# A change to a kernel

A Trainium2 kernel in raw Bass. Each change is traced through the code before it is run; then its result is given, and at the end why.

## The inputs

From the reference program:

~~~python
D_MODEL = 2048
BATCH = 1
SEQ = 256
DEPTH = 1
CHUNK = 64
MIX_WIDTH = D_MODEL
RWKV_WIDTH = MIX_WIDTH // 2
RWKV_HEAD = 64
RWKV_HEADS = RWKV_WIDTH // RWKV_HEAD
DECAY_LORA = max(32, int(round(1.8 * RWKV_WIDTH ** 0.5 / 32)) * 32)
ICL_LORA = max(32, int(round(1.8 * RWKV_WIDTH ** 0.5 / 32)) * 32)
GATE_LORA = max(32, int(round(0.6 * RWKV_WIDTH ** 0.8 / 32)) * 32)
DECAY_SCALE = math.exp(-0.5)
GN_EPS = 64e-5
SWA_WIDTH = MIX_WIDTH - RWKV_WIDTH
SWA_HEAD = 64
SWA_Q_HEADS = SWA_WIDTH // SWA_HEAD
SWA_KV_HEADS = 4
SWA_GROUP = SWA_Q_HEADS // SWA_KV_HEADS
WINDOW = 128
WINDOW_CHUNKS = WINDOW // CHUNK
ROPE_THETA = 500000.0
ROT_DIM = SWA_HEAD // 4
NEG_INF = -1e30
MEM_LEN = 256
X_HEADS = 4
X_HEAD = D_MODEL // X_HEADS
D_FF = int(round(8 * D_MODEL / 3 / 256)) * 256
CONV_WIDTH = 3
RMS_EPS = 1e-6
N_RWKV_IN = 3 * RWKV_WIDTH + DECAY_LORA + ICL_LORA + GATE_LORA
N_SWA_IN = (SWA_Q_HEADS + 2 * SWA_KV_HEADS) * SWA_HEAD
N_IN = N_RWKV_IN + N_SWA_IN
~~~

The reference program's inputs, by name, type and shape:

~~~text
x: float32 [1, 256, 2048]
mem: float32 [1, 256, 2048]
positions: int32 [1, 256]
norm_mix_pre: float32 [1, 2048]
norm_mix_post: float32 [1, 2048]
w_in: float32 [1, 2048, 4896]
shift_mu: float32 [1, 3360]
w0: float32 [1, 1024]
w_lora_up: float32 [1, 64, 1024]
a0: float32 [1, 1024]
a_lora_up: float32 [1, 64, 1024]
g_lora_up: float32 [1, 160, 1024]
k_k: float32 [1, 1024]
k_a: float32 [1, 1024]
r_k: float32 [1, 16, 64]
ln_x_w: float32 [1, 1024]
ln_x_b: float32 [1, 1024]
attn_sinks: float32 [1, 16]
w_out: float32 [1, 2048, 2048]
norm_cross_pre: float32 [1, 2048]
norm_cross_post: float32 [1, 2048]
mem_norm: float32 [2048]
wq_x: float32 [1, 2048, 2048]
wk_x: float32 [1, 2048, 2048]
wv_x: float32 [1, 2048, 2048]
wo_x: float32 [1, 2048, 2048]
norm_ffn_pre: float32 [1, 2048]
norm_ffn_post: float32 [1, 2048]
w_up: float32 [1, 2048, 10752]
conv_w: float32 [1, 3, 5376]
conv_b: float32 [1, 5376]
w_down: float32 [1, 5376, 2048]
~~~

## The kernel

This version passes the check below. Parts that the changes do not touch are left out, as marked.

~~~python
import math
import concourse.bass as bass
from concourse import mybir
from contextlib import ExitStack
F32, F32R, I32 = mybir.dt.float32, mybir.dt.float32r, mybir.dt.int32
ALU, ACT, AX = mybir.AluOpType, mybir.ActivationFunctionType, mybir.AxisListType
D, SEQ, MEM, P = 2048, 256, 256, 128
KT = D // P
TT = SEQ // P
CH = 64
NCH = SEQ // CH
RW, HD = 1024, 64
# ... lines 13 to 17 left out
XHEADS, XHD = 4, 512
DECAY_SCALE = math.exp(-0.5)
GN_EPS, RMS_EPS = 64e-5, 1e-6
# ... lines 21 to 23 left out
B_SWA, B_LORA, B_RKV, B_WK, B_WV, B_OUT, B_WQ, B_WO, B_UP, B_DOWN = 0, 3, 4, 10, 14, 18, 22, 26, 30, 51
N_UP, N_DOWN = 21, 4
# ... lines 26 to 31 stand in the diff
    return COLS if B_LORA <= g < B_WV or B_WQ <= g < B_WO or B_UP <= g < B_DOWN else ROWS
# ... lines 33 to 39 stand in the diff
    yield from [("rope",), H, H, H, ("swa_kT",), ("swa_qT", 0), H, H]
# ... lines 41 to 46 left out
def rwkv_steps():
    H = HERE
    yield from [("uv_zero", 0)]
    for G in range(4):
# ... lines 51 to 90 left out
def weave(steps, hus):
    hus = list(hus)
    out = [hus.pop(0) if s == HERE else s for s in steps]
    return out, hus
# ... lines 95 to 102 left out
    return out + hus[done:]
# ... lines 104 to 121 stand in the diff
            cross += spread(jobs, half_units(B_WQ + h + 1, B_WQ + h + 2))
# ... lines 123 to 129 stand in the diff
        for s in part:
# ... lines 131 to 137 left out
def build(nc, a, out):
    mix_steps, cross_steps, ffn_steps = schedule()
    ctx = ExitStack()
    with ctx:
        base = 16640
        def sb(name, shape, dt, at):
            return nc.alloc_sbuf_tensor_at(name, [P] + list(shape), dt, offset=base + at)
# ... lines 145 to 158 left out
        colA, colB, colC = const("colA", [P]), const("colB", [P]), const("colC", [P])
        ident, hones = const("ident", [P]), const("hones", [P])
# ... lines 161 to 166 left out
        ssq = const("ssq", [TT, 4])
        stat = const("stat", [8, TT])
        soft = const("soft", [6, 4])
        assert at[0] <= 106496, at
        R = 106496
        feat = sb("feat", [32, SEQ], F32, R)
        y_T = feat[:, 0:KT]
        junk = sb("junk", [D], F32, R + 16384)
        slot_at = [R + 32768 + 2048 * i for i in range(4)]
        lora = sb("lora", [3, SEQ], F32, R + 40960)
        lora_w = sb("lora_w", [3, 2 * P], F32, R + 44032)
        stage = sb("stage", [2, 4, SEQ + 1], F32, R + 47104)
        fill_tmp = sb("fill_tmp", [2, 4, SEQ], F32, R + 47104)
        pack = sb("pack", [3, P], F32, R + 47104)
        pos_i = sb("pos_i", [P], I32, R + 47104 + 1536)
        ang = sb("ang", [6, TT, 8], F32, R + 47104 + 2048)
        S = R + 55360
        rows0 = sb("rows0", [TT, D], F32, S)
        zq = sb("zq", [TT, 24, HD], F32, S + 16384)
# ... lines 186 to 189 left out
        rope = sb("rope", [4, 20, 8], F32, S + 40960)
# ... lines 191 to 197 left out
        decay, rate, kk, inv_norm, cum, exp_neg, k_new, y_grp, bonus0, bonus1 = (
            sb(name, [2, SEQ], F32, o) for name, o in zip(
                ("decay", "rate", "kk", "inv_norm", "cum", "exp_neg", "k_new", "y_grp", "bonus0", "bonus1"), slot_at))
        bonus = [bonus0, bonus1]
        y_sq, rstd, bonus_v, gate_g = decay, rate, kk, exp_neg
# ... lines 203 to 210 left out
        y_rows = sb("y_rows", [TT, D], F32, R + 16384)
        x_res = sb("x_res", [TT, D], F32, R + 32768)
        kx = sb("kx", [KT, MEM], F32, R + 49152)
        vx = sb("vx", [TT, 4, 512], F32, R + 65536)
        g_post = sb("g_post", [D], F32, R + 81920)
# ... lines 216 to 220 left out
        F = R + 86016
# ... lines 222 to 226 left out
        y_fin = sb("y_fin", [TT, D], F32, 65536)
        x_fin = sb("x_fin", [TT, D], F32, 81920)
        g_fin = sb("g_fin", [D], F32, F)
        acc = [ctx.enter_context(nc.psum_tensor(f"acc{i}", [P, 1024], F32)) for i in range(2)]
# ... lines 231 to 234 left out
        def S_(name):
            if name not in sems:
                sems[name] = ctx.enter_context(nc.semaphore(name))
            return sems[name]
        raw_loaded = [S_(f"raw_loaded{j}") for j in range(4)]
        rawd_loaded = [S_(f"rawd_loaded{j}") for j in range(RAW_D)]
        hi_ready, lo_ready, used = S_("hi_ready"), S_("lo_ready"), S_("used")
        evac_done = S_("evac_done")
# ... lines 243 to 254 left out
            eng.wait_ge(job_free[n % 2], n // 2 + 1)
# ... lines 256 to 261 stand in the diff
            return js[n % 2]
# ... lines 263 to 265 left out
            return 1 if c % 2 == 0 else 0
# ... lines 267 to 274 stand in the diff
                src[B_SWA + i] = (w_in, N_RWKV + 512 * i, 512)
# ... lines 276 to 295 left out
            with sp.Fori(0, N_UP) as b:
                for j in range(4):
                    sp.wait_ge(lo_ready, (b + B_UP) * HU + (2 * j + 2 - HU))
                    for part in range(2):
                        sp.dma_start(raw[:, j, :, part * 256:part * 256 + 256],
                                     a["w_up"][0, j * 512:(j + 1) * 512, bass.ds(b * 256 + part * DFF, 256)]
# ... lines 302 to 308 stand in the diff
                             a["w_down"][0, k * 256:(k + 1) * 256, bass.ds(b * 512, 512)]
# ... lines 310 to 312 left out
            with sp.Fori(1, N_DOWN) as b:
# ... lines 314 to 332 stand in the diff
            for name, c in (("w0", C_W0), ("a0", C_A0), ("k_k", C_KK), ("k_a", C_KA), ("ln_x_w", C_LNW), ("ln_x_b", C_LNB)):
                vec(name, 8, 0, c)
                n += 1
            pool.dma_start(pack[C_RK:C_RK + 8, 0, :], a["r_k"].rearrange("l (f h) d -> (l f) (h d)", h=2)).then_inc(S_("pack_loaded"), 16)
            pool.dma_start(pack[0:26, 1, :], a["shift_mu"][:, 0:26 * P].rearrange("l (f p) -> (l f) p", p=P)).then_inc(S_("pack_loaded"), 16)
            pool.dma_start(pack[26:27, 1, 0:32], a["shift_mu"][:, 26 * P:26 * P + 32]).then_inc(S_("pack_loaded"), 16)
            vec("conv_b", FT_FF, 1, CB_CB)
# ... lines 340 to 347 stand in the diff
                cnt[0] += 1
                ins.then_inc(marks, 1)
                pool.wait_ge(marks, cnt[0])
# ... lines 351 to 360 stand in the diff
            mark(nc.gpsimd.memset(lvl_t[:], 0.0))
# ... lines 362 to 383 left out
            nc.gpsimd.memset(reset[:].rearrange("p (c t) -> p c t", t=CH)[:, :, 0:1], 0.0).then_inc(S_("masks"), 1)
            produced(pool, "fill", 0, 2)
# ... lines 386 to 392 stand in the diff
                    produced(pool, "lora_wa", G - 1)
# ... lines 394 to 402 left out
            xv = a["x"].rearrange("b (t p) d -> p (b t) d", p=P)
            pool.dma_start(x_res[:], xv).then_inc(S_("xres_loaded"), 16)
            pool.dma_start(g_post[:], a["norm_mix_post"][0].partition_broadcast(P)).then_inc(S_("gpost_loaded"), 16)
# ... lines 406 to 414 stand in the diff
            pool.dma_start(x_fin[:], out.rearrange("b (t p) d -> p (b t) d", p=P)).then_inc(S_("x2_loaded"), 16)
            pool.wait_ge(S_("actl_ready"), N_UP)
            pool.dma_start(g_fin[:], a["norm_ffn_post"][0].partition_broadcast(P)).then_inc(S_("gpost_loaded"), 16)
        @block.scalar
        def _(act):
            A = nc.scalar.activation
            def w_high(q, g, k, n=512, up=False):
                j = k // 2
                if up:
                    act.wait_ge(raw_loaded[j], g * 32 + (32 - 16 * B_UP))
                else:
                    act.wait_ge(raw_loaded[j], g * 16 + 16)
                if not (isinstance(q, int) and q < SLOTS):
                    act.wait_ge(used, q + (1 - SLOTS))
                A(w_hi[:, k % SLOTS, :, 0:n], raw[:, j, 2 * (k % 2):2 * (k % 2) + 2, 0:n], ACT.Copy).then_inc(hi_ready, 1)
            def w_high_down(b, m):
                act.wait_ge(rawd_loaded[m % RAW_D], b * 48 + 16 * (m // RAW_D + 1))
                act.wait_ge(used, b * HD_DOWN + (Q_DOWN - 2 + m))
                A(w_hi[:, m % SLOTS_D], raw_d[:, m % RAW_D], ACT.Copy).then_inc(hi_ready, 1)
            def width(g):
                return 288 if g == B_LORA else 512
# ... lines 436 to 448 stand in the diff
                if g < B_SWA + 2:
                    A(zq[:, :, 8 * g:8 * g + 8, :].rearrange("p t h d -> p t (h d)"),
                      p[:].rearrange("p (t n) -> p t n", t=TT), ACT.Copy).then_inc(evac_done, 1)
# ... lines 452 to 475 left out
                elif B_WQ <= g < B_WO:
                    i = g - B_WQ
# ... lines 478 to 504 stand in the diff
                    g, j = s[1:]
# ... lines 506 to 515 left out
                elif s[0] == "swa_pT":
# ... lines 517 to 520 left out
                    A(prob_T[:, j].rearrange("p h t -> p (h t)"), p[:, 0:512], ACT.Copy).then_inc(job_free[n % 2], 1)
# ... lines 522 to 527 stand in the diff
                    for f in range(2):
# ... lines 529 to 531 left out
                elif what == "lora_g":
                    p = job_wait_full(act, n)
# ... lines 534 to 541 stand in the diff
                    act.wait_ge(S_("cum_ready"), G + 1)
                    A(decay[:], decay[:], ACT.Exp).then_inc(S_("exp_ready"), 1)
                    A(exp_neg[:], cum[:], ACT.Exp, scale=-1.0).then_inc(S_("exp_ready"), 1)
# ... lines 545 to 561 left out
                elif what == "scan_u":
                    p = job_wait_full(act, n)
                    h = half(s[2])
# ... lines 565 to 571 stand in the diff
# ... lines 572 to 575 left out
                    for j in range(TT):
                        last = A(xp[:, h % 2, j], p[:, j * 256:j * 256 + 256], ACT.Exp, bias=stat[:, 6, j:j + 1],
                                 scale=XHD ** -0.5, accum_out=stat[:, 7, j:j + 1])
# ... lines 579 to 587 left out
            def walk(steps):
                for n, *s in steps:
                    if s[0] == "hu":
                        g, k = s[1:]
                        lead(g, k)
# ... lines 593 to 613 stand in the diff
                            act.wait_ge(used, HU * FREE_AT[f])
# ... lines 615 to 618 left out
                        A(x_hi[:, 4 * i:4 * i + 4].rearrange("p f t -> p (f t)"),
                          y_T[:, 4 * i:4 * i + 4].rearrange("p f t -> p (f t)"), ACT.Copy).then_inc(xh_ready, 1)
                    elif s[0].startswith("swa"):
# ... lines 622 to 636 stand in the diff
                        for k in range(HU):
                            g2, k2 = (r, k + 3) if k + 3 < HU else (r + 1, k + 3 - HU)
                            if not (r == 1 and k + 3 >= HU):
                                w_high(b2 * (2 * HU) + ((g0 + g2) * HU + k2), b2 * 2 + (g0 + g2), k2)
                            elif g0 == B_OUT:
                                w_high(b2 * (2 * HU) + ((g0 + g2) * HU + k2), b2 * 2 + (g0 + g2), k2)
                            else:
                                act.wait_ge(raw_loaded[k2 // 2], b2 * (16 * 3) + 16 * (B_WO + 3))
# ... lines 645 to 651 stand in the diff
            walk(cross_steps)
# ... lines 653 to 694 stand in the diff
            V = nc.vector
            chain, counts = [0], {}
            def link(ins):
                chain[0] += 1
                ins.then_inc(S_("dve_chain"), 1)
                dve.wait_ge(S_("dve_chain"), chain[0])
            def give(ins, name):
                counts[name] = counts.get(name, 0) + 1
                ins.then_inc(S_(name), 1)
                dve.wait_ge(S_(name), counts[name])
            def free_job(ins, n):
                ins.then_inc(job_free[n % 2], 1)
                dve.wait_ge(job_free[n % 2], n // 2 + 1)
            def w_low(q, k, n=512):
                dve.wait_ge(hi_ready, q + 1)
                V.tensor_tensor(w_lo[:, k % SLOTS, :, 0:n], raw[:, k // 2, 2 * (k % 2):2 * (k % 2) + 2, 0:n],
                                w_hi[:, k % SLOTS, :, 0:n].bitcast(F32), ALU.subtract).then_inc(lo_ready, 1)
            def w_low_down(b, m):
                dve.wait_ge(hi_ready, b * HD_DOWN + (Q_DOWN + m + 1))
                V.tensor_tensor(w_lo[:, m % SLOTS_D], raw_d[:, m % RAW_D],
# ... lines 715 to 724 stand in the diff
                    dve.wait_ge(xh_ready, 4 * f + i - 1)
                gain = colA[:, G_COL[f] + 4 * i:G_COL[f] + 4 * i + 4].unsqueeze(2)
# ... lines 727 to 733 left out
            def angles():
# ... lines 735 to 770 left out
            def swa(n, s):
# ... lines 772 to 777 left out
                elif s[0] == "swa_scores":
                    g, j = s[1:]
                    consumed(dve, *s)
# ... lines 781 to 786 stand in the diff
                    link(V.tensor_tensor(s4[0].rearrange("p (h f) -> p h f", h=2), s4[0].rearrange("p (h f) -> p h f", h=2), sk, ALU.max))
# ... lines 788 to 814 left out
            def rwkv(n, s):
                what, G = s[0], s[1]
# ... lines 817 to 822 stand in the diff
                    give(V.tensor_tensor(inv_norm[:], kk[:], kk[:], ALU.mult), "kk_sq")
# ... lines 824 to 944 left out
            def lead(g, k):
                g2, k2 = (g, k + 3) if k + 3 < HU else (g + 1, k + 3 - HU)
# ... lines 947 to 955 stand in the diff
                        g, k = s[1:]
# ... lines 957 to 967 stand in the diff
                        dve.wait_ge(S_("trig_ready"), 1)
# ... lines 969 to 974 stand in the diff
                    elif s[0] == "rope":
# ... lines 976 to 978 left out
                    elif s[0].startswith("x_"):
# ... lines 980 to 1022 stand in the diff
# ... lines 1023 to 1039 left out
            def mult_block(i, r):
                dve.wait_ge(S_("gelu_ready"), i + 1)
                V.tensor_tensor(act32[:, r], gelu[:, r], acc[(B_UP + r) % 2][:, 512:1024].rearrange("p (f t) -> p f t", f=2),
                                ALU.mult).then_inc(evac_done, 1)
            def low_block(i, r):
# ... lines 1045 to 1073 stand in the diff
            def products(g, par, k, kind, f, n=512):
# ... lines 1075 to 1081 left out
                for kt in range(2):
                    x = 2 * k + kt
                    first, final = x == 0, x == KT - 1
# ... lines 1085 to 1091 left out
                    else:
                        for c in range(n // P + (n % P > 0)):
                            o = acc[par][:, SEQ * c:SEQ * c + SEQ]
                            cs = slice(P * c, P * c + P)
# ... lines 1096 to 1099 left out
            def begin(n):
                if n >= 2:
                    pe.wait_ge(job_free[n % 2], n // 2)
                return js[n % 2]
            def end(ins, n):
# ... lines 1105 to 1115 stand in the diff
                                           rows[:, t, P * (4 * i + c):P * (4 * i + c) + P], ident[:])
# ... lines 1117 to 1263 left out
            def cross(n, s):
# ... lines 1265 to 1281 left out
                            last = mm(p[:, SEQ * c:SEQ * c + SEQ], vx[:, m, h, P * c:P * c + P], xp_T[:, h % 2, m], m == 0, m == 1)
# ... lines 1283 to 1293 stand in the diff
                    elif s[0] == "hu":
# ... lines 1295 to 1304 left out
            def loop_rows(g0, f):
                with pe.Fori(0, 2) as b2:
                    for r in range(2):
                        for k in range(HU):
                            products(b2 * 2 + (g0 + r), (g0 + r) % 2, k, ROWS, f)
            walk(mix_steps)
            loop_rows(B_OUT, 2)
# ... lines 1312 to 1319 stand in the diff
                        products(i2 * 2 + (B_UP + 1 + r), (B_UP + 1 + r) % 2, k, COLS, None)
            with pe.Fori(0, N_DOWN // 2) as b2:
                for r in range(2):
                    par = (B_DOWN + r) % 2
# ... lines 1324 to 1355 left out
~~~

## The check

Each version is built for the chip and then run in the instruction-level simulator with its race detector on. The run must end, and the outputs must be finite and agree with the reference within bounds. A version can fail by a data race, a semaphore race, a deadlock, NaN or inf, wrong values, a read of memory that it has not written, or a refusal by the build. The simulator fills memory that was never written with NaN and refuses most reads of bytes that still belong to an earlier tile.

## Change 1, to the kernel above

~~~diff
--- before.py
+++ after.py
@@ -26,6 +26,7 @@
 HU = 8
 Q_DOWN = B_DOWN * HU
 HD_DOWN = FT_FF // 2
+AHEAD = 6
 SLOTS, SLOTS_D, RAW_D = 4, 3, 7
 COLS, ROWS = "cols", "rows"
 def kind_of(g):
@@ -33,7 +34,7 @@
 FIRST_OF_FILL = {B_SWA: 0, B_WK: 1, B_OUT: 2, B_WQ: 3, B_WO: 4, B_UP: 5}
 LEVELS = (2, 4, 8, 16, 32)
 HERE = ("hu",)
-NO_JOB = ("hu", "mem_norm", "fill_T", "rope", "uv_zero", "prep_kk", "prep_decay", "prep_k", "prep_bonus",
+NO_JOB = ("hu", "mem_sq", "mem_scale", "angles", "fill_T", "rope", "uv_zero", "prep_kk", "prep_decay", "prep_k", "prep_bonus",
           "prep_kr", "prep_bk", "gn_out")
 def swa_steps():
     H = HERE
@@ -104,18 +105,20 @@
 def half_units(g0, g1):
     return [("hu", g, k) for g in range(g0, g1) for k in range(HU)]
 def schedule():
-    mix = [("params",)] + [("fill", 0, i) for i in range(4)]
-    mix += half_units(B_SWA, B_SWA + 1) + [("mem_norm",)]
-    mix += half_units(B_SWA + 1, B_LORA)
+    H = HERE
+    mix, left = weave([("gain",), ("fill", 0, 0), ("fill", 0, 1), H, ("fill", 0, 2), H, ("fill", 0, 3), H, H, H,
+                       ("mem_sq",), H, H, ("params",), H, ("mem_scale",), H, H, ("angles",)],
+                      half_units(B_SWA, B_LORA))
+    mix += left
     steps, left = weave(swa_steps(), half_units(B_LORA, B_WK))
     mix += steps + left[:-2] + [("prep_kk", 0)] + left[-2:] + [("lora_wa", 0), ("kk_norm", 0)]
-    H = HERE
     steps, left = weave([("fill", 1, 0), ("fill", 1, 1), ("prep_decay", 0), H, ("fill", 1, 2), ("prep_k", 0), H,
                          ("fill", 1, 3), ("prep_bonus", 0), H, ("prep_kr", 0), ("prep_bk", 0), H]
                         + list(rwkv_steps()), half_units(B_WK, B_OUT))
     mix += steps + left
     mix += [("fill_T", 2, i) for i in range(4)]
-    cross = [("fill", 3, i) for i in range(4)] + half_units(B_WQ, B_WQ + 1)
+    cross, left = weave([("fill", 3, 0), ("fill", 3, 1), H, ("fill", 3, 2), H, ("fill", 3, 3)], half_units(B_WQ, B_WQ + 1))
+    cross += left
     for h in range(XHEADS):
         jobs = list(cross_jobs(h))
         if h < XHEADS - 1:
@@ -123,7 +126,8 @@
         else:
             cross += jobs
     cross += [("fill_T", 4, i) for i in range(4)]
-    ffn = [("fill", 5, i) for i in range(4)]
+    ffn, left = weave([("fill", 5, 0), ("fill", 5, 1), H, ("fill", 5, 2), H, ("fill", 5, 3)], half_units(B_UP, B_UP + 1))
+    ffn += left
     n, out = 0, []
     for part in (mix, cross, ffn):
         steps = []
@@ -256,6 +260,7 @@
         G_COL = {0: 0, 1: 16, 3: 32, 5: 48}
         C_W0, C_A0, C_KK, C_KA, C_RK, C_LNW, C_LNB = (64 + 8 * i for i in range(7))
         CB_MU, CB_CB, CB_POS = 0, 27, 96
+        N_PACK = 14
         block = ctx.enter_context(nc.Block())
         def job_wait_full(eng, n):
             eng.wait_ge(job_full[n % 2], n // 2 + 1)
@@ -267,8 +272,10 @@
         @block.sync
         def _(sp):
             xv = a["x"].rearrange("b (t p) d -> p (b t) d", p=P)
-            for j in range(TT):
-                sp.dma_start(rows0[:, j], xv[:, j]).then_inc(S_("x_loaded"), 16)
+            sp.dma_start(rows0[:, 0], xv[:, 0]).then_inc(S_("x_loaded0"), 16)
+            sp.wait_ge(S_("pack_zero"), 1)
+            sp.dma_start(pack[0:KT, 0, :], a["norm_mix_pre"].rearrange("l (f p) -> (l f) p", p=P)).then_inc(S_("gain_loaded"), 16)
+            sp.dma_start(rows0[:, 1], xv[:, 1]).then_inc(S_("x_loaded1"), 16)
             w_in = a["w_in"]
             src = {}
             for i in range(3):
@@ -302,7 +309,7 @@
                                      .rearrange("(k p) n -> p k n", p=P)).then_inc(raw_loaded[j], 16)
             def load_down(b, k, first):
                 if first:
-                    sp.wait_ge(lo_ready, Q_DOWN)
+                    sp.wait_ge(lo_ready, Q_DOWN - HU + 2 * (k // 2) + 2)
                 else:
                     sp.wait_ge(lo_ready, b * HD_DOWN + (Q_DOWN + k - RAW_D + 1))
                 sp.dma_start(raw_d[:, k % RAW_D],
@@ -314,19 +321,24 @@
                 for k in range(HD_DOWN):
                     load_down(b, k, False)
             ov = out.rearrange("b (t p) d -> p (b t) d", p=P)
-            for j in range(TT):
-                sp.wait_ge(S_("result"), j + 1)
-                sp.dma_start(ov[:, j], x_fin[:, j]).then_inc(S_("result_stored"), 16)
-            sp.wait_ge(S_("result_stored"), 16 * TT)
+            for c in range(4):
+                sp.wait_ge(S_("result"), TT * (c + 1))
+                cs = slice(512 * c, 512 * c + 512)
+                sp.dma_start(ov[:, :, cs], x_fin[:, :, cs]).then_inc(S_("result_stored"), 16)
+            sp.wait_ge(S_("result_stored"), 16 * 4)
         @block.gpsimd
         def _(pool):
             nc.gpsimd.memset(pack[:], 0.0).then_inc(S_("pack_zero"), 1)
             pool.wait_ge(S_("pack_zero"), 1)
+            nc.gpsimd.memset(ident[:], 0.0).then_inc(S_("ident_zero"), 1)
+            pool.wait_ge(S_("ident_zero"), 1)
+            nc.gpsimd.affine_select(out=ident[:], in_=ident[:], compare_op=ALU.not_equal, fill=1.0, base=0,
+                                    pattern=[[-1, P]], channel_multiplier=1).then_inc(S_("ident_ready"), 1)
             def vec(name, rows, t, row):
                 pool.dma_start(pack[row:row + rows, t, :],
                                a[name].rearrange("l (f p) -> (l f) p", p=P)).then_inc(S_("pack_loaded"), 16)
-            n = 0
-            for f, name in ((0, "norm_mix_pre"), (3, "norm_cross_pre"), (5, "norm_ffn_pre")):
+            n = 1
+            for f, name in ((3, "norm_cross_pre"), (5, "norm_ffn_pre")):
                 vec(name, 16, 0, G_COL[f])
                 n += 1
             pool.dma_start(pack[16:32, 0, :], a["mem_norm"].rearrange("(f p) -> f p", p=P)).then_inc(S_("pack_loaded"), 16)
@@ -340,8 +352,8 @@
             pool.dma_start(pack[0:3 * FT_FF, 2, :], a["conv_w"].rearrange("l w (f p) -> (l w f) p", p=P)).then_inc(S_("pack_loaded"), 16)
             pool.dma_start(pos_i[96:98, :], a["positions"].rearrange("b (t p) -> (b t) p", p=P)).then_inc(S_("pos_loaded"), 16)
             pool.dma_start(sink[:], a["attn_sinks"].partition_broadcast(P).rearrange("q l n -> q (l n)")).then_inc(S_("sink_loaded"), 16)
-            n += 6
-            assert n * 16 == 15 * 16
+            n += 5
+            assert n == N_PACK
             marks = S_("mask_step")
             cnt = [0]
             def mark(ins):
@@ -351,10 +363,7 @@
             def pick(ap, pattern, op, base_, cm, fill):
                 mark(nc.gpsimd.affine_select(out=ap, in_=ap, compare_op=op, fill=fill, base=base_,
                                              pattern=pattern, channel_multiplier=cm))
-            mark(nc.gpsimd.memset(ident[:], 0.0))
-            pick(ident[:], [[-1, P]], ALU.not_equal, 0, 1, 1.0)
-            S_("masks")
-            nc.gpsimd.memset(hones[:], 0.0).then_inc(S_("ident_ready"), 1)
+            mark(nc.gpsimd.memset(hones[:], 0.0))
             mark(nc.gpsimd.memset(mask_sc[:], 1.0))
             mark(nc.gpsimd.memset(mask_low[:], -1.0))
             mark(nc.gpsimd.memset(lvl_x[:], 0.0))
@@ -386,7 +395,7 @@
             produced(pool, "fill", 0, 3)
             mv = a["mem"].rearrange("b (t p) d -> p (b t) d", p=P)
             for j in range(TT):
-                pool.dma_start(rows0[:, j], mv[:, j]).then_inc(S_("mem_loaded"), 16)
+                pool.dma_start(rows0[:, j], mv[:, j]).then_inc(S_(f"mem_loaded{j}"), 16)
             for G in range(4):
                 c = slice(256 * G, 256 * G + 256)
                 if G:
@@ -406,9 +415,9 @@
             for b in range(4):
                 pool.dma_start(kx[:, 4 * b:4 * b + 4, :], kx_d[b].rearrange("p (f m) -> p f m", f=4)).then_inc(S_("kv_loaded"), 16)
                 pool.dma_start(vx[:, :, b, :], vx_d[b].rearrange("p (t n) -> p t n", t=2)).then_inc(S_("kv_loaded"), 16)
-            pool.wait_ge(S_("xres_ready"), TT)
+            pool.wait_ge(evac_done, B_WQ)
             pool.dma_start(g_post[:], a["norm_cross_post"][0].partition_broadcast(P)).then_inc(S_("gpost_loaded"), 16)
-            pool.wait_ge(S_("xres_ready"), 2 * TT)
+            pool.wait_ge(S_("xres_ready"), 16)
             pool.dma_start(out.rearrange("b (t p) d -> p (b t) d", p=P), x_res[:]).then_inc(S_("x2_stored"), 16)
             pool.wait_ge(S_("x2_stored"), 16)
             pool.wait_ge(used, Q_DOWN)
@@ -436,13 +445,10 @@
             def lead(g, k):
                 g2, k2 = (g, k + 3) if k + 3 < HU else (g + 1, k + 3 - HU)
                 w_high(g2 * HU + k2, g2, k2, width(g2), g2 >= B_UP)
-            def rows_out(dst, b, sq):
-                par = acc[sq]
+            def rows_squares(dst, b, par):
                 for j in range(TT):
-                    A(dst[:, j, bass.ds(b * 512, 512)], par[:, j * 512:j * 512 + 512], ACT.Copy)
-                    last = A(par[:, j * 512:j * 512 + 512], par[:, j * 512:j * 512 + 512], ACT.Square,
-                             accum_out=ssq[:, j, bass.ds(b, 1)])
-                last.then_inc(evac_done, 1)
+                    A(dst[:, j, bass.ds(b * 512, 512)], acc[par][:, j * 512:j * 512 + 512], ACT.Square,
+                      accum_out=ssq[:, j, bass.ds(b, 1)]).then_inc(S_("squared"), 1)
             def evac(g):
                 p = acc[g % 2]
                 act.wait_ge(used, HU * (g + 1))
@@ -478,27 +484,38 @@
                     A(y_T[:, 4 * i:4 * i + 4].rearrange("p f t -> p (f t)"), p[:], ACT.Copy).then_inc(evac_done, 1)
             def nf(g):
                 return 3 if g == B_LORA else 4
-            def stat_sqrt(i, sem):
-                act.wait_ge(S_(sem + "_ms"), 1)
-                A(stat[:, i], stat[:, i], ACT.Sqrt).then_inc(S_(sem + "_rt"), 1)
-            for j in range(TT):
-                act.wait_ge(S_("x_loaded"), 16 * TT)
-                A(junk[:], rows0[:, j], ACT.Square, accum_out=ssq[:, j, 0:1]).then_inc(S_("x_ssq"), 1)
-                act.wait_ge(S_("x_ssq"), j + 1)
-            stat_sqrt(0, "x")
-            for k in range(3):
-                w_high(k, 0, k)
+            def preload(name):
+                nc.scalar.preload_act_table_set(name)
+            logs = [0]
+            def log_exp(t, name):
+                logs[0] += 1
+                A(t, t, ACT.Ln).then_inc(S_("log_ready"), 1)
+                act.wait_ge(S_("log_ready"), logs[0])
+                A(t, t, ACT.Exp, scale=-0.5).then_inc(S_(name), 1)
+            def stat_root(i, name):
+                act.wait_ge(S_(name + "_ms"), 1)
+                log_exp(stat[:, i], name + "_inv")
+            def row_squares(rows, k, name):
+                for j in range(TT):
+                    act.wait_ge(S_(f"{name}_loaded{j}"), 16)
+                    A(junk[:], rows[:, j], ACT.Square, accum_out=ssq[:, j, k:k + 1]).then_inc(S_(name + "_ssq"), 1)
+                    act.wait_ge(S_(name + "_ssq"), j + 1)
+            def scale_rows(dst, src, i, name):
+                act.wait_ge(S_(name + "_inv"), 1)
+                for c in range(4):
+                    A(dst[:, 1, 512 * c:512 * c + 512], src[:, 1, 512 * c:512 * c + 512], ACT.Copy,
+                      scale=stat[:, i, 1:2]).then_inc(S_(name + "_rows1"), 1)
+            preload("natural_log_exp_and_others")
+            row_squares(rows0, 0, "x")
+            stat_root(0, "x")
+            scale_rows(rows0, rows0, 0, "x")
+            w_high(0, 0, 0)
+            w_high(1, 0, 1)
             def fill_high(f, i, src):
                 if i == 0 and f:
                     act.wait_ge(used, HU * FREE_AT[f])
                 consumed(act, "fill", f, i)
                 A(x_hi[:, 4 * i:4 * i + 4].rearrange("p f t -> p (f t)"), src.rearrange("p f t -> p (f t)"), ACT.Copy).then_inc(xh_ready, 1)
-            logs = [0]
-            def inv_root(t, name):
-                logs[0] += 1
-                A(t[:], t[:], ACT.Ln).then_inc(S_("log_ready"), 1)
-                act.wait_ge(S_("log_ready"), logs[0])
-                A(t[:], t[:], ACT.Exp, scale=-0.5).then_inc(S_(name), 1)
             def swa(n, s):
                 if s[0] == "swa_scores":
                     p = job_wait_full(act, n)
@@ -522,6 +539,7 @@
             def rwkv(n, s):
                 what, G = s[0], s[1]
                 if what == "lora_wa":
+                    preload("sigmoid_and_others")
                     p = job_wait_full(act, n)
                     if G >= 2:
                         act.wait_ge(S_("yt_ready"), G - 1)
@@ -534,8 +552,9 @@
                     act.wait_ge(S_("kr_ready"), min(G + 2, 4))
                     A(gate_g[:].rearrange("p f t -> p (f t)"), p[:, 0:512], ACT.Copy).then_inc(job_free[n % 2], 1)
                 elif what == "kk_norm":
+                    preload("natural_log_exp_and_others")
                     consumed(act, *s)
-                    inv_root(inv_norm, "kk_rt")
+                    log_exp(inv_norm[:], "kk_rt")
                 elif what == "prep_k":
                     if G == 0:
                         produced(act, "swa_qT", 3)
@@ -565,7 +584,7 @@
                     A(uv[h, s[2]].rearrange("p i d -> p (i d)"), p[h, 0:256], ACT.Copy).then_inc(job_free[n % 2], 1)
                 elif what == "gn_var":
                     consumed(act, *s)
-                    inv_root(rstd, "gn_rt")
+                    log_exp(rstd[:], "gn_rt")
             def cross(n, s):
                 h = s[1]
                 if s[0] == "x_scores":
@@ -593,21 +612,25 @@
                         if k == HU - 1:
                             evac(g)
                             if g == B_LORA:
+                                preload("sigmoid_and_others")
                                 act.wait_ge(S_("shifted"), 1)
                                 A(lora[0:64, 0], lora[0:64, 0], ACT.Tanh).then_inc(S_("lora_act"), 1)
                                 A(lora[:, 1], lora[:, 1], ACT.Sigmoid).then_inc(S_("lora_act"), 1)
                                 A(lora[0:32, 2], lora[0:32, 2], ACT.Sigmoid).then_inc(S_("lora_act"), 1)
-                    elif s[0] == "mem_norm":
-                        for j in range(TT):
-                            act.wait_ge(S_("mem_loaded"), 16 * TT)
-                            A(junk[:], rows0[:, j], ACT.Square, accum_out=ssq[:, j, 1:2]).then_inc(S_("mem_ssq"), 1)
-                            act.wait_ge(S_("mem_ssq"), j + 1)
-                        stat_sqrt(1, "mem")
+                    elif s[0] == "mem_sq":
+                        row_squares(rows0, 1, "mem")
+                    elif s[0] == "mem_scale":
+                        stat_root(1, "mem")
+                        scale_rows(rows0, rows0, 1, "mem")
+                    elif s[0] == "angles":
                         act.wait_ge(S_("ang_ready"), 1)
                         A(trig[:].rearrange("p a t i -> p (a t i)"), ang[:, 1:3].rearrange("p a t i -> p (a t i)"), ACT.Sin).then_inc(S_("trig_ready"), 1)
+                        preload("natural_log_exp_and_others")
                     elif s[0] == "fill":
                         f, i = s[1:]
                         fill_high(f, i, fill_buf(f, i))
+                        if (f, i) == (0, 0):
+                            w_high(2, 0, 2)
                     elif s[0] == "fill_T":
                         f, i = s[1:]
                         if i == 0:
@@ -622,15 +645,19 @@
                         swa(n, s)
                     elif s[0].startswith("x_"):
                         cross(n, s)
-                    elif s[0] not in ("params", "rope"):
+                    elif s[0] not in ("gain", "params", "rope"):
                         rwkv(n, s)
             def residual(i):
-                stat_sqrt(2 + i, f"post{i}")
+                stat_root(2 + i, f"post{i}")
                 if i < 2:
-                    for j in range(TT):
-                        act.wait_ge(S_("xres_ready"), TT * i + j + 1)
-                        A(y_rows[:, j], x_res[:, j], ACT.Square, accum_out=ssq[:, j, 0:1]).then_inc(S_(f"pre{i}_ssq"), 1)
-                    stat_sqrt(5, f"pre{i}")
+                    for c in range(4):
+                        for j in range(TT):
+                            act.wait_ge(S_("xres_ready"), 8 * i + 2 * c + j + 1)
+                            last = A(y_rows[:, j, 512 * c:512 * c + 512], x_res[:, j, 512 * c:512 * c + 512], ACT.Square,
+                                     accum_out=ssq[:, j, c:c + 1])
+                    last.then_inc(S_(f"pre{i}_ssq"), 1)
+                    stat_root(5, f"pre{i}")
+                    scale_rows(y_rows, x_res, 5, f"pre{i}")
             def loop_rows(g0):
                 with act.Fori(0, 2) as b2:
                     for r in range(2):
@@ -645,7 +672,7 @@
                                 act.wait_ge(used, b2 * (2 * HU) + ((g0 + g2) * HU + k2 + 1 - SLOTS))
                                 A(w_hi[:, k2 % SLOTS], raw[:, k2 // 2, 2 * (k2 % 2):2 * (k2 % 2) + 2], ACT.Copy).then_inc(hi_ready, 1)
                         act.wait_ge(used, b2 * (2 * HU) + (g0 + r + 1) * HU)
-                        rows_out(y_rows, b2 * 2 + r, (g0 + r) % 2)
+                        rows_squares(y_rows, b2 * 2 + r, (g0 + r) % 2)
             walk(mix_steps)
             loop_rows(B_OUT)
             residual(0)
@@ -653,42 +680,57 @@
             loop_rows(B_WO)
             residual(1)
             walk(ffn_steps)
-            def up_step(i, r, last, first):
+            def up_step(i, r, last):
                 for k in range(HU):
                     if not (last and k + 3 >= HU):
                         g2, k2 = (0, k + 3) if k + 3 < HU else (1, k + 3 - HU)
                         w_high(i * HU + ((B_UP + g2) * HU + k2), i + (B_UP + g2), k2, 512, True)
-                    if not first and k == 2:
+                    if k == 2:
                         act.wait_ge(S_("conv_ready"), i)
                         A(gelu[:, 1 - r], conv[:, 1 - r], ACT.Gelu).then_inc(S_("gelu_ready"), 1)
-                    if not first and k == 5:
+                    if k == 5:
                         act.wait_ge(evac_done, i + B_UP)
                         A(act_hi[:, bass.ds(i * 2 - 2, 2)], act32[:, 1 - r], ACT.Copy).then_inc(S_("acth_ready"), 1)
+                if last:
+                    w_high_down(0, 0)
+                    w_high_down(0, 1)
+                gate_out(i, r)
+            def gate_out(i, r):
                 act.wait_ge(used, i * HU + (B_UP + 1) * HU)
                 A(gate[:, r, :, 2:SEQ + 2], acc[(B_UP + r) % 2][:, 0:512].rearrange("p (f t) -> p f t", f=2), ACT.Copy).then_inc(S_("gate_ready"), 1)
+            preload("gelu_and_others")
             act.wait_ge(S_("gate_zero"), 1)
             act.wait_ge(S_("x2_stored"), 16)
-            up_step(0, 0, False, True)
-            up_step(1, 1, False, False)
+            gate_out(0, 0)
+            up_step(1, 1, False)
             with act.Fori(1, (N_UP - 1) // 2) as i2:
-                up_step(i2 * 2, 0, False, False)
-                up_step(i2 * 2 + 1, 1, False, False)
-            up_step(N_UP - 1, 0, True, False)
+                up_step(i2 * 2, 0, False)
+                up_step(i2 * 2 + 1, 1, False)
+            up_step(N_UP - 1, 0, True)
+            w_high_down(0, 2)
+            w_high_down(0, 3)
             act.wait_ge(S_("conv_ready"), N_UP)
             A(gelu[:, 0], conv[:, 0], ACT.Gelu).then_inc(S_("gelu_ready"), 1)
+            w_high_down(0, 4)
             act.wait_ge(evac_done, B_DOWN)
             A(act_hi[:, FT_FF - 2:FT_FF], act32[:, 0], ACT.Copy).then_inc(S_("acth_ready"), 1)
-            with act.Fori(0, N_DOWN // 2) as b2:
-                w_high_down(b2 * 2, 0)
-                w_high_down(b2 * 2, 1)
+            w_high_down(0, 5)
+            preload("natural_log_exp_and_others")
+            def down_pair(b, last):
                 for r in range(2):
-                    for m in range(2, HD_DOWN):
-                        w_high_down(b2 * 2 + r, m)
-                    if r == 0:
-                        w_high_down(b2 * 2 + 1, 0)
-                        w_high_down(b2 * 2 + 1, 1)
-                    act.wait_ge(used, b2 * (2 * HD_DOWN) + (Q_DOWN + (r + 1) * HD_DOWN))
-                    rows_out(y_fin, b2 * 2 + r, (B_DOWN + r) % 2)
+                    for m in range(2 if r else AHEAD, HD_DOWN):
+                        w_high_down(b + r, m)
+                    if not (last and r):
+                        w_high_down(b + (r + 1), 0)
+                        w_high_down(b + (r + 1), 1)
+                    act.wait_ge(used, b * HD_DOWN + (Q_DOWN + (r + 1) * HD_DOWN))
+                    rows_squares(y_fin, b + r, (B_DOWN + r) % 2)
+                if not last:
+                    for m in range(2, AHEAD):
+                        w_high_down(b + 2, m)
+            with act.Fori(0, N_DOWN // 2 - 1) as b2:
+                down_pair(b2 * 2, False)
+            down_pair(N_DOWN - 2, True)
             residual(2)
         @block.vector
         def _(dve):
@@ -715,10 +757,13 @@
                                 w_hi[:, m % SLOTS_D].bitcast(F32), ALU.subtract).then_inc(lo_ready, 1)
             def bc(t, shape):
                 return t.broadcast_to(shape)
-            def mean_square(i, k, name):
-                give(V.tensor_scalar(stat[:, i], ssq[:, :, k], 1.0 / D, RMS_EPS, ALU.mult, ALU.add), name + "_ms")
-                dve.wait_ge(S_(name + "_rt"), 1)
-                link(V.reciprocal(stat[:, i], stat[:, i]))
+            def mean_square(i, sums, name):
+                give(V.tensor_scalar(stat[:, i], sums, 1.0 / D, RMS_EPS, ALU.mult, ALU.add), name + "_ms")
+            def scale_rows(dst, src, i, name):
+                dve.wait_ge(S_(name + "_inv"), 1)
+                for c in range(4):
+                    V.tensor_scalar(dst[:, 0, 512 * c:512 * c + 512], src[:, 0, 512 * c:512 * c + 512],
+                                    stat[:, i, 0:1], None, ALU.mult).then_inc(S_(name + "_rows0"), 1)
             def fill(n, f, i):
                 p = job_wait_full(dve, n)
                 if i >= 2:
@@ -781,6 +826,7 @@
                     pr = prob[:, j]
                     if j == 0:
                         link(V.memset(prob[0:64, 0, :, 64:128], NEG_INF))
+                    dve.wait_ge(S_("sink_loaded"), 16)
                     sk = sink[:, 4 * g:4 * g + 4].rearrange("p (f h) -> p h f", h=2)
                     s4 = [soft[:, i] for i in range(5)]
                     link(V.tensor_reduce(s4[0], pr, AX.X, ALU.max))
@@ -817,6 +863,8 @@
                 r, k, v = (feat[:, i + 2 * G:i + 2 * G + 2] for i in (0, 16, 24))
                 col = lambda c, f: colA[:, c + 2 * G + f:c + 2 * G + f + 1]
                 if what == "prep_kk":
+                    if G == 0:
+                        dve.wait_ge(S_("masks"), 1)
                     for f in range(2):
                         last = V.tensor_scalar(kk[:, f], k[:, f], col(C_KK, f), None, ALU.mult)
                     link(last)
@@ -947,9 +995,15 @@
                 w_low(g2 * HU + k2, k2, 288 if g2 == B_LORA else 512)
             def walk(steps):
                 for n, *s in steps:
-                    if s[0] == "params":
+                    if s[0] == "gain":
                         p = job_wait_full(dve, n)
-                        for i, t in enumerate((colA, colB, colC)):
+                        free_job(V.tensor_copy(colA[:, 0:KT], p[:, 0:KT]), n)
+                    elif s[0] == "params":
+                        dve.wait_ge(S_("pos_loaded"), 16)
+                        give(V.tensor_copy(pack[96:98, 1], pos_i[96:98]), "pos_float")
+                        p = job_wait_full(dve, n)
+                        V.tensor_copy(colA[:, KT:P], p[:, KT:P])
+                        for i, t in ((1, colB), (2, colC)):
                             last = V.tensor_copy(t[:], p[:, P * i:P * i + P])
                         free_job(last, n)
                     elif s[0] == "hu":
@@ -957,11 +1011,13 @@
                         lead(g, k)
                         if k == HU - 1 and B_LORA <= g < B_WK:
                             shift(g)
-                    elif s[0] == "mem_norm":
+                    elif s[0] == "mem_sq":
+                        pass
+                    elif s[0] == "mem_scale":
                         dve.wait_ge(S_("mem_ssq"), TT)
-                        mean_square(1, 1, "mem")
-                        for j in range(TT):
-                            give(V.tensor_scalar(rows0[:, j], rows0[:, j], stat[:, 1, j:j + 1], None, ALU.mult), "mem_rows")
+                        mean_square(1, ssq[:, :, 1], "mem")
+                        scale_rows(rows0, rows0, 1, "mem")
+                    elif s[0] == "angles":
                         dve.wait_ge(xh_ready, 4)
                         V.memset(v_win[64:128, 0], 0.0).then_inc(S_("vwin_zero"), 1)
                         angles()
@@ -969,6 +1025,8 @@
                         V.memset(stage[:, :, :, 0:1], 0.0).then_inc(S_("stage_zero"), 1)
                     elif s[0] == "fill":
                         fill(n, *s[1:])
+                        if tuple(s[1:]) == (0, 0):
+                            w_low(2, 2)
                     elif s[0] == "fill_T":
                         f, i = s[1:]
                         low_fill(f, i, y_T[:, 4 * i:4 * i + 4])
@@ -980,43 +1038,47 @@
                         cross(n, s)
                     else:
                         rwkv(n, s)
-            def residual(i, y, x, g, last_block):
+            def rows_out(dst, b, par, i, g):
+                dve.wait_ge(S_("gpost_loaded"), 16 * (i + 1))
+                for j in range(TT):
+                    dve.wait_ge(S_("squared"), b * 2 + (8 * i + j + 1))
+                    last = V.tensor_tensor(dst[:, j, bass.ds(b * 512, 512)], acc[par][:, j * 512:j * 512 + 512],
+                                           g[:, bass.ds(b * 512, 512)], ALU.mult)
+                last.then_inc(evac_done, 1)
+            def residual(i, y, x, last_block):
+                dve.wait_ge(S_("squared"), 8 * (i + 1))
                 dve.wait_ge(evac_done, last_block)
-                link(V.tensor_reduce(stat[:, 2 + i], ssq[:], AX.X, ALU.add))
-                give(V.tensor_scalar(stat[:, 2 + i], stat[:, 2 + i], 1.0 / D, RMS_EPS, ALU.mult, ALU.add), f"post{i}_ms")
-                dve.wait_ge(S_(f"post{i}_rt"), 1)
-                link(V.reciprocal(stat[:, 2 + i], stat[:, 2 + i]))
-                dve.wait_ge(S_("gpost_loaded"), 16 * (i + 1))
+                link(V.tensor_reduce(stat[:, 7], ssq[:], AX.X, ALU.add))
+                mean_square(2 + i, stat[:, 7], f"post{i}")
+                dve.wait_ge(S_(f"post{i}_inv"), 1)
                 dve.wait_ge(S_("x2_loaded" if i == 2 else "xres_loaded"), 16)
-                for j in range(TT):
-                    link(V.scalar_tensor_tensor(y[:, j], y[:, j], stat[:, 2 + i, j:j + 1], g[:], ALU.mult, ALU.mult))
-                    give(V.tensor_tensor(x[:, j], x[:, j], y[:, j], ALU.add), "result" if i == 2 else "xres_ready")
+                for c in range(4):
+                    cs = slice(512 * c, 512 * c + 512)
+                    for j in range(TT):
+                        V.scalar_tensor_tensor(x[:, j, cs], y[:, j, cs], stat[:, 2 + i, j:j + 1], x[:, j, cs],
+                                               ALU.mult, ALU.add).then_inc(S_("result" if i == 2 else "xres_ready"), 1)
                 if i < 2:
-                    dve.wait_ge(S_(f"pre{i}_ssq"), TT)
-                    mean_square(5, 0, f"pre{i}")
-                    for j in range(TT):
-                        give(V.tensor_scalar(y[:, j], x[:, j], stat[:, 5, j:j + 1], None, ALU.mult), f"pre{i}_rows")
-            def loop_rows(g0):
+                    dve.wait_ge(S_(f"pre{i}_ssq"), 1)
+                    link(V.tensor_reduce(stat[:, 7], ssq[:], AX.X, ALU.add))
+                    mean_square(5, stat[:, 7], f"pre{i}")
+                    scale_rows(y, x, 5, f"pre{i}")
+            def loop_rows(g0, i):
                 with dve.Fori(0, 2) as b2:
-                    for m in range(2 * HU):
-                        w_low(b2 * (2 * HU) + (g0 * HU + m + 3), (m + 3) % HU)
+                    for r in range(2):
+                        for k in range(HU):
+                            w_low(b2 * (2 * HU) + ((g0 + r) * HU + k + 3), (k + 3) % HU)
+                        rows_out(y_rows, b2 * 2 + r, (g0 + r) % 2, i, g_post)
             dve.wait_ge(S_("x_ssq"), TT)
-            mean_square(0, 0, "x")
-            for j in range(TT):
-                give(V.tensor_scalar(rows0[:, j], rows0[:, j], stat[:, 0, j:j + 1], None, ALU.mult), "x_rows")
-            dve.wait_ge(S_("pos_loaded"), 16)
-            dve.wait_ge(S_("pack_zero"), 1)
-            give(V.tensor_copy(pack[96:98, 1], pos_i[96:98]), "pos_float")
-            dve.wait_ge(S_("masks"), 1)
-            dve.wait_ge(S_("sink_loaded"), 16)
-            for k in range(3):
-                w_low(k, k)
+            mean_square(0, ssq[:, :, 0], "x")
+            scale_rows(rows0, rows0, 0, "x")
+            w_low(0, 0)
+            w_low(1, 1)
             walk(mix_steps)
-            loop_rows(B_OUT)
-            residual(0, y_rows, x_res, g_post, B_WQ)
+            loop_rows(B_OUT, 0)
+            residual(0, y_rows, x_res, B_WQ)
             walk(cross_steps)
-            loop_rows(B_WO)
-            residual(1, y_rows, x_res, g_post, B_UP)
+            loop_rows(B_WO, 1)
+            residual(1, y_rows, x_res, B_UP)
             walk(ffn_steps)
             dve.wait_ge(xh_ready, 4 * 5 + 4)
             dve.wait_ge(S_("x2_stored"), 16)
@@ -1045,29 +1107,45 @@
                 dve.wait_ge(S_("acth_ready"), i + 1)
                 V.tensor_tensor(act_lo[:, bass.ds(i * 2, 2)], act32[:, r], act_hi[:, bass.ds(i * 2, 2)].bitcast(F32),
                                 ALU.subtract).then_inc(S_("actl_ready"), 1)
-            def up_step(i, r, first, last):
+            def up_step(i, r, last):
                 for k in range(HU):
-                    if not first and k == 0:
+                    if k == 0:
                         conv_block(i - 1, 1 - r)
-                    if not first and k == 3:
+                    if k == 3:
                         mult_block(i - 1, 1 - r)
-                    if not first and k == 6:
+                    if k == 6:
                         low_block(i - 1, 1 - r)
                     if not (last and k + 3 >= HU):
                         w_low(i * HU + (B_UP * HU + k + 3), (k + 3) % HU)
-            up_step(0, 0, True, False)
-            up_step(1, 1, False, False)
+            up_step(1, 1, False)
             with dve.Fori(1, (N_UP - 1) // 2) as i2:
-                up_step(i2 * 2, 0, False, False)
-                up_step(i2 * 2 + 1, 1, False, False)
-            up_step(N_UP - 1, 0, False, True)
+                up_step(i2 * 2, 0, False)
+                up_step(i2 * 2 + 1, 1, False)
+            up_step(N_UP - 1, 0, True)
+            w_low_down(0, 0)
+            w_low_down(0, 1)
             conv_block(N_UP - 1, 0)
+            w_low_down(0, 2)
+            w_low_down(0, 3)
             mult_block(N_UP - 1, 0)
+            w_low_down(0, 4)
             low_block(N_UP - 1, 0)
-            with dve.Fori(0, N_DOWN // 2) as b2:
-                for m in range(2 * HD_DOWN):
-                    w_low_down(b2 * 2 + m // HD_DOWN, m % HD_DOWN)
-            residual(2, y_fin, x_fin, g_fin, B_DOWN + N_DOWN)
+            w_low_down(0, 5)
+            def down_pair(b, last):
+                for r in range(2):
+                    for m in range(2 if r else AHEAD, HD_DOWN):
+                        w_low_down(b + r, m)
+                    if not (last and r):
+                        w_low_down(b + (r + 1), 0)
+                        w_low_down(b + (r + 1), 1)
+                    rows_out(y_fin, b + r, (B_DOWN + r) % 2, 2, g_fin)
+                if not last:
+                    for m in range(2, AHEAD):
+                        w_low_down(b + 2, m)
+            with dve.Fori(0, N_DOWN // 2 - 1) as b2:
+                down_pair(b2 * 2, False)
+            down_pair(N_DOWN - 2, True)
+            residual(2, y_fin, x_fin, B_DOWN + N_DOWN)
         @block.tensor
         def _(pe):
             T = nc.tensor
@@ -1105,11 +1183,12 @@
                 ins.then_inc(job_full[n % 2], 1)
             def mm(o, l, r, start=True, stop=True):
                 return T.matmul(o, l, r, start=start, stop=stop, skip_group_check=True)
-            ROWS_OF = {0: (rows0, "x_rows"), 1: (rows0, "mem_rows"), 3: (y_rows, "pre0_rows"), 5: (y_rows, "pre1_rows")}
+            ROWS_OF = {0: (rows0, "x"), 1: (rows0, "mem"), 3: (y_rows, "pre0"), 5: (y_rows, "pre1")}
             def fill(n, f, i):
                 p = begin(n)
-                rows, ready = ROWS_OF[f]
-                pe.wait_ge(S_(ready), TT)
+                rows, name = ROWS_OF[f]
+                pe.wait_ge(S_(name + "_rows0"), i + 1)
+                pe.wait_ge(S_(name + "_rows1"), i + 1)
                 for c in range(4):
                     for t in range(TT):
                         last = T.transpose(p[:, SEQ * c + P * t:SEQ * c + P * t + P],
@@ -1283,11 +1362,15 @@
                 end(last, n)
             def walk(steps):
                 for n, *s in steps:
-                    if s[0] == "params":
+                    if s[0] == "gain":
+                        p = begin(n)
+                        pe.wait_ge(S_("ident_ready"), 1)
+                        pe.wait_ge(S_("gain_loaded"), 16)
+                        end(T.transpose(p[:, 0:KT], pack[0:KT, 0], ident[0:KT, 0:KT]), n)
+                    elif s[0] == "params":
                         p = begin(n)
                         pe.wait_ge(S_("pos_float"), 1)
-                        pe.wait_ge(S_("pack_loaded"), 15 * 16)
-                        pe.wait_ge(S_("masks"), 1)
+                        pe.wait_ge(S_("pack_loaded"), N_PACK * 16)
                         for i in range(3):
                             last = T.transpose(p[:, P * i:P * i + P], pack[:, i], ident[:])
                         end(last, n)
@@ -1312,8 +1395,6 @@
             walk(cross_steps)
             loop_rows(B_WO, 4)
             walk(ffn_steps)
-            for k in range(HU):
-                products(B_UP, B_UP % 2, k, COLS, 5)
             with pe.Fori(0, (N_UP - 1) // 2) as i2:
                 for r in range(2):
                     for k in range(HU):
~~~

### Trace

1. The hunks in order.
 - Constants: `AHEAD = 6`; `NO_JOB` gets mem_sq, mem_scale, angles.
 - Schedule: a new job `gain`; fills 0, 3 and 5 woven with half units; `params` moved behind fill 0; block B_UP moved into the ffn walk.
 - SP: x split over two semaphores, a gain load into pack rows 0 to 15, earlier down loads, column-wise result stores.
 - Pool: ident built first, N_PACK = 14, mem_loaded0/1, new gates for g_post and the x2 store.
 - ACT: `rows_squares`, Ln/Exp roots, row 1 scaling, table preloads, down look-ahead.
 - DVE: row 0 scaling, `rows_out` with evac_done, chunked residual, down look-ahead.
 - PE: waits per row chunk, `gain`, fewer waits in `params`.

2. Pack count: cross and ffn gains 2, mem_norm 1, six vecs, r_k 1, shift_mu 2, conv_b 1, conv_w 1, which is 14. The assert gives 1+2+6+5 = 14. `pe.wait_ge(S_("pack_loaded"), N_PACK * 16)` closes it. The gain transpose takes [16,128] to p[:, 0:16], and `params` copies KT:P, so colA is complete.

3. Did masks or sink lose a wait on DVE? Sink is awaited in swa_scores and masks at prep_kk. Masks read before that are covered: Pool waits after each `mark`, then issues the mem DMAs; ACT waits mem_loaded, and DVE waits mem_ssq in mem_scale. Only the last memset, `reset`, needs the masks semaphore itself. PE waits ident_ready in `gain`.

4. Fills: DVE scales rows0[:,0], ACT scales rows0[:,1], four increments each. PE fill i waits both at i+1, and fill i reads columns 512i to 512i+511. Pool loads mem only after `produced(pool, "fill", 0, 3)`. Closed.

5. `rows_squares` and `rows_out`: can ACT and DVE meet in a PSUM bank? ACT reads 512 fp32 at j*512, which is bank j of the accumulator, and increments squared. DVE waits b*2+8i+j+1. For i=0, b=0, DVE reads bank 0 while ACT reads bank 1; the last trip, i=2, b=3, j=1, waits 24. The Trainium skill makes a collision a matter of bank and quadrant, and these banks differ. The ACT write of dst precedes the same wait. evac_done now comes from two engines, but each DVE increment follows ACT's earlier evacuations through squared, and ACT resumes after post_ms. g_post is reloaded after evac_done 22, when all four row blocks have been read.

6. Residual: 8 xres_ready per call. ACT waits 8i+2c+j+1, up to 16 for i=1, and Pool waits 16. DVE reads y after evac_done, its own increments. ssq is rewritten only after post_ms has followed the reduce. `result` is column-major, so SP's 2, 4, 6, 8 match.

7. First up block in the walk: w_high at g=30 waits 30*32+32-480 = 512, which is 480 plus two parts. evac(30) meets none of the printed branches; the middle ones are left out. gate_out(0, 0) then reads acc[0].

8. Down look-ahead. HD_DOWN = 21, Q_DOWN = 408. High m=0 waits used 406, m=1 407, m=2 408; slots 0, 1, 2 were last used by half units 404, 405, 406, so they are free. Early raw_d loads wait 400+2*(k//2)+2, the count at which raw part k//2 is consumed, if raw_d lies over raw (the allocation is left out). High 3 waits 409, so PE must finish down unit 0 before actl_ready reaches 21; PE's wait there is left out, so no cycle is shown. For b=2 in the last `down_pair`, units 0 to 5 have been made by the loop pass. Closed as far as printed.

9. What lies under the fills now that `params` comes later? `fill_tmp = sb("fill_tmp", [2, 4, SEQ], F32, R + 47104)` covers 8192 bytes, 4096 per slot. `pack` is at the same R + 47104 with 1536 bytes, and `pos_i` at +1536 with 512 bytes. So slot 0 covers all of pack and pos_i.
 Before, `("params",)` preceded every fill: PE had transposed pack, and DVE had copied pos_i, before DVE wrote a fill buffer. Now gain, fill 0,0 to 0,3, mem_sq and several half units precede params.

10. Does fill 0 use fill_tmp? The body of `fill_buf(f, i)` is left out. Printed evidence: DVE fill waits `xh_ready` at 4f+i-1 from i=2, the pace of two buffers. In `angles`, `dve.wait_ge(xh_ready, 4)` stands before writes of v_win, ang (R+49152) and stage (R+47104). Four xh_ready increments are exactly ACT's reads of the fill 0 buffers. ang and stage lie in fill_tmp, so the wait has its plain meaning if fill 0 lives there. If fill 0 lived in y_T (R to R+16384), the wait would protect neither; v_win's place is not printed. The argument f shows a choice, but x_res already overlaps fill_tmp in fills 3 and 5, which accounts for it. The use is likely, not shown.

11. Follow that case. DVE's fill 0,0 waits for its transposes: gain_loaded, ident_ready, x_rows0 and x_rows1. None follows Pool's pack DMAs (norm_cross_pre, w0, shift_mu, conv_w) or pos_loaded. DVE waits pos_loaded only at `params`, and PE waits pack_loaded only there. So DVE's writes of slot 0 at fills 0,0 and 0,2 are unordered with the DMA writes of pack rows and pos_i. Even if the loads landed first, the scaled x would replace the parameters before their transpose. No printed line separates them.

12. Remaining places. The down evacuations alternate accumulators and the next block but one waits for evac_done. stat[:,7] is rewritten in cross after residual(0) has used it. The table preload names agree with sets the Trainium skill lists.

13. Weighing: counts, slots and banks close. The open and heaviest point is the moved `params`: pack and pos_i share bytes with fill_tmp, and the order that protected them is gone. If fill 0 uses fill_tmp, as the xh_ready wait suggests, the first failure should be a data race between the pack DMAs and DVE's first fill; wrong values would follow behind it. If fill 0 uses another buffer, the version should pass. The forecast leans to the race.

Verdict before the run: it fails with a data race (chance of passing: 45 in 100).

### Result

The version read memory that it had not written, or went out of bounds.

~~~text
RuntimeError: Attempt to read data for sbuf tensor fill_tmp_76 (id: 33) accessed memory that's potentially conflicting with
  - pack_77 (line 148, 
~~~

## Trying a fix

Steps 9 to 11 found this fault: moving `params` behind fill 0 lets slot 0 of `fill_tmp` and `pack` live together at R + 47104. The message names `fill_tmp_76` being read against `pack_77`; it is cut after line 148. The repair needs disjoint bytes for `pack` and `pos_i`, and `lora` is unused until block B_LORA.

~~~diff
--- before.py
+++ after.py
@@ -182,6 +182,6 @@
         stage = sb("stage", [2, 4, SEQ + 1], F32, R + 47104)
         fill_tmp = sb("fill_tmp", [2, 4, SEQ], F32, R + 47104)
-        pack = sb("pack", [3, P], F32, R + 47104)
-        pos_i = sb("pos_i", [P], I32, R + 47104 + 1536)
+        pack = sb("pack", [3, P], F32, R + 40960)
+        pos_i = sb("pos_i", [P], I32, R + 40960 + 1536)
         ang = sb("ang", [6, TT, 8], F32, R + 47104 + 2048)
         S = R + 55360
~~~

The two tensors take 2048 of the 3072 bytes of `lora` and end below `lora_w` at R + 44032. DVE passes the `params` job wait, which follows PE's transposes, before any shift fills `lora`. Fill 0 then keeps its bytes, and the late `params` stays. The risks are a left-out tensor on these bytes or a first writer of `lora` other than DVE, and a second fault in the residual or down look-ahead that this early stop hid. Chance of passing: 66 in 100.

The patched version passed the check.

The run confirms that `pack` and `pos_i` at R + 40960 clear the refused read, and that no second fault shows in the residual or the down look-ahead; the patched version was not run on a chip. The patch cures the fault: the bytes are now disjoint from `fill_tmp`, no wait is added, and nothing of the change is given up. That `lora` is unused until block B_LORA rested partly on left-out lines.

## Why change 1 failed

The rule is the check's own: most reads of bytes that still belong to an earlier tile are refused. Before the change `mix = [("params",)] + ...` protected the shared bytes, since PE had transposed `pack` before any fill was written. The message names the tensor that was read, not the instruction; a read of a fill 0 buffer, such as the one in `fill_high`, is likely but not shown.

A chip (not run) could be harmed too: nothing printed orders the two uses. A fill that lands over loaded parameters destroys them before the transpose, and a load that lands over a fill destroys the scaled x before it is read.

The trace in hindsight. Steps 9 to 11 reached the true pair of buffers; step 13 went wrong in the class. It forecast "a data race between the pack DMAs and DVE's first fill" and never asked what the stated check does with two tensor names on the same bytes. The check says that the simulator "refuses most reads of bytes that still belong to an earlier tile", so a refused read deserved to be weighed against a data race.

Step 10 called the use of `fill_tmp` by fill 0 likely, and the run bears it out: moving `pack` and `pos_i` alone was enough to pass. The wait `dve.wait_ge(xh_ready, 4)` in front of the writes of `ang` and `stage` was good evidence, and a 45 per cent chance of passing gave it too little weight. The byte counts of step 9 and the 14 of step 2 recount correctly.

To carry over. When a change moves the last reader of a buffer behind the first writer of another buffer at overlapping offsets, add up both byte ranges. Under this check expect a refused read of the aliased bytes as well as a race.
